# A change to a kernel

A Trainium2 kernel in raw Bass. Each change is traced through the code before it is run; then its result is given, and at the end why.

## The inputs

From the reference program:

~~~python
D_MODEL = 1024
BATCH = 1
SEQ = 256
DEPTH = 2
GRID_W = 64
N_MIXERS = 2
NORM_EPS = 1e-6
ROPE_THETA = 10000.0
RET_HEADS = 4
RET_DK = 256
RET_DV = 512
RET_QK = RET_HEADS * RET_DK
RET_V = RET_HEADS * RET_DV
RET_CHUNK = 128
ATT_HEADS = 8
ATT_KV_HEADS = 2
ATT_HD = 128
ATT_GROUP = ATT_HEADS // ATT_KV_HEADS
ATT_Q = ATT_HEADS * ATT_HD
ATT_KV = ATT_KV_HEADS * ATT_HD
Q_BLOCK = 128
D_FF = 2816
N_EXPERTS = 8
TOP_K = 2
D_FF_EXPERT = 3584
kernel_name = 'hybrid_retention_gqa_moe_adaln_encoder'
_drawn_inputs = setup_inputs
def setup_inputs(seed: int = 0) -> dict:
    key = jax.random.key(seed)
    ks = iter(jax.random.split(key, 40))
    D = D_MODEL
    def nrm(shape, scale):
        return jax.random.normal(next(ks), shape, jnp.float32) * scale
    def gain(n):
        return 1.0 + nrm((n,), 0.02)
    a = 5.0 + jnp.arange(RET_HEADS, dtype=jnp.float32)
    base_logit = jnp.log(2.0 ** a - 1.0)
    inp = {}
    inp['x'] = nrm((BATCH, SEQ, D), 1.0)
    inp['c'] = nrm((BATCH, D), 1.0)
    inp['l0_ada_w'] = nrm((D, 6 * D), 0.5 * D ** -0.5)
    inp['l0_ada_b'] = nrm((6 * D,), 0.01)
    inp['l0_norm1_g'] = gain(D)
    inp['l0_norm2_g'] = gain(D)
    inp['l0_ret_w_in'] = nrm((D, 2 * RET_QK + 2 * RET_V), D ** -0.5)
    inp['l0_ret_decay_logit'] = base_logit[None, :] + nrm((2, RET_HEADS), 0.01)
    inp['l0_ret_gn_g'] = gain(RET_V)
    inp['l0_ret_w_out'] = nrm((RET_V, D), RET_V ** -0.5)
    inp['l0_ffn_w_gate'] = nrm((D, D_FF), D ** -0.5)
    inp['l0_ffn_w_up'] = nrm((D, D_FF), D ** -0.5)
    inp['l0_ffn_w_down'] = nrm((D_FF, D), D_FF ** -0.5)
    inp['l1_ada_w'] = nrm((D, 6 * D), 0.5 * D ** -0.5)
    inp['l1_ada_b'] = nrm((6 * D,), 0.01)
    inp['l1_norm1_g'] = gain(D)
    inp['l1_norm2_g'] = gain(D)
    inp['l1_attn_w_qkv'] = nrm((D, ATT_Q + 2 * ATT_KV), D ** -0.5)
    inp['l1_attn_q_norm_g'] = gain(ATT_HD)
    inp['l1_attn_k_norm_g'] = gain(ATT_HD)
    inp['l1_attn_w_out'] = nrm((ATT_Q, D), ATT_Q ** -0.5)
    inp['l1_moe_w_router'] = nrm((D, N_EXPERTS), D ** -0.5)
    inp['l1_moe_b_router'] = nrm((N_EXPERTS,), 0.01)
    inp['l1_moe_w_gate'] = nrm((N_EXPERTS, D, D_FF_EXPERT), D ** -0.5)
    inp['l1_moe_w_up'] = nrm((N_EXPERTS, D, D_FF_EXPERT), D ** -0.5)
    inp['l1_moe_w_down'] = nrm((N_EXPERTS, D_FF_EXPERT, D), D_FF_EXPERT ** -0.5)
    inp['final_ada_w'] = nrm((D, 2 * D), 0.5 * D ** -0.5)
    inp['final_ada_b'] = nrm((2 * D,), 0.01)
    inp['final_norm_g'] = gain(D)
    return inp
def setup_inputs(seed=0):
    import zlib
    import numpy as np
    out = dict(_drawn_inputs(seed))
    spreads = {}
    factors = {'l0_ada_b': 3.97,
     'l0_norm1_g': 5.802,
     'l0_norm2_g': 5.995,
     'l0_ret_gn_g': 6.686,
     'l1_ada_b': 4.733,
     'l1_norm1_g': 8.0,
     'l1_norm2_g': 18.632,
     'l1_attn_q_norm_g': 8.0,
     'l1_attn_k_norm_g': 8.0,
     'l1_moe_b_router': 29.209,
     'final_ada_b': 4.39,
     'final_norm_g': 7.756}
    for name, (base, spread) in spreads.items():
        noise = np.random.default_rng([zlib.crc32(name.encode()), seed]).standard_normal(out[name].shape)
        drawn = base * np.exp(spread * noise) if base else spread * noise
        out[name] = jnp.asarray(drawn.astype(out[name].dtype))
    for name, factor in factors.items():
        out[name] = (out[name] * factor).astype(out[name].dtype)
    return out
~~~

## The kernel

This version passes the check below. Parts that the changes do not touch are left out, as marked.

~~~python
from contextlib import ExitStack
import numpy as np
import concourse.bass as bass
from concourse import mybir
P = 128
D = 1024
SEQ = 256
TT = SEQ // P
KT = D // P
GRID_W = 64
RH, RDK, RDV = 4, 256, 512
RQK, RV = RH * RDK, RH * RDV
W_IN = 2 * RQK + 2 * RV
AH, AKV, AHD = 8, 2, 128
QKV = (AH + 2 * AKV) * AHD
FF = 2816
E = 8
# ... lines 18 to 30 left out
CB = 512
U_RET = 0
N_IN = W_IN // CB
U_ROUT = U_RET + 2 * N_IN
FCH = 256
# ... lines 36 to 38 left out
QKV_ORDER = (2, 0, 1)
# ... lines 40 to 49 left out
AK = KT // 2
# ... lines 51 to 56 left out
HALF = D // 2
C_ID = 0
C_ONE = C_ID + P
# ... lines 60 to 67 left out
def shape_constants():
# ... lines 69 to 75 left out
    for n, cc, cs in ((64, C_RC, C_RS), (32, C_AC, C_AS)):
        fr = (np.float32(ROPE_THETA) ** (-np.arange(n, dtype=np.float32) * np.float32(2.0) / np.float32(2 * n))).astype(np.float32)
        for half in range(2):
            ang = (pos[half][:, None] * fr[None]).astype(np.float32)
            for t in range(TT):
                o = (t * 2 + half) * n
                c[:, cc + o:cc + o + n] = np.cos(ang[t * P:(t + 1) * P])
                c[:, cs + o:cs + o + n] = np.sin(ang[t * P:(t + 1) * P])
    c[:, C_EPS] = EPS
    j = np.arange(P)[:, None]
    i = np.arange(SEQ)[None]
    dist = np.zeros((P, 2, TT, SEQ), np.float32)
    for jt in range(TT):
        d = i - (j + jt * P)
# ... lines 90 to 100 stand in the diff
        top = [0]
        def at(name, shape, offset, dt=F32):
            return nc.alloc_sbuf_tensor_at(name, [P] + shape, dt, offset=base + 4 * offset)
        def sb(name, shape, dt=F32):
            o = top[0]
            n = int(np.prod(shape))
            top[0] = o + (n + 7) // 8 * 8
            return at(name, shape, o, dt)
        def sem(name):
            return ctx.enter_context(nc.semaphore(name))
        stage = sb("stage", [RING, UW])
        lo = at("lo", [RING, UW], 0, F32R)
        hi = sb("hi", [HRING, UW], F32R)
# ... lines 114 to 120 stand in the diff
        gn = at("gn", [RV], h_at)
# ... lines 122 to 130 stand in the diff
        rstd = sb("rstd", [TT])
        warm = sb("warm", [8])
        declog = sb("declog", [2 * RH])
        decexp = sb("decexp", [2 * RH])
        decln = sb("decln", [2 * RH])
        gstat = sb("gstat", [8, 6])
        gmv = sb("gmv", [8, 2])
# ... lines 138 to 141 left out
        R = top[0]
        KW = 256
        hT_hi = at("hT_hi", [KT, SEQ], R, F32R)
        hT_lo = at("hT_lo", [KT, SEQ], R + 8 * KW, F32R)
        squares1 = at("squares1", [TT, D], R)
        squares = at("squares", [TT, D], R + 28 * KW)
        pre_w = [at(f"pre_w{i}", [KT, 2, HALF], R + 32 * i * KW) for i in range(2)]
        proj = at("proj", [N_IN, TT, CB], R + 16 * KW)
        dec = at("dec", [2, TT * SEQ], R + 4 * KW)
        rqT = at("rqT", [2, 2, SEQ], R + 8 * KW)
# ... lines 152 to 157 stand in the diff
        faT_hi = at("faT_hi", [2, SEQ], R + 20 * KW, F32R)
        faT_lo = at("faT_lo", [2, SEQ], R + 22 * KW, F32R)
        oT_hi = at("oT_hi", [AH, SEQ], R, F32R)
        oT_lo = at("oT_lo", [AH, SEQ], R + 8 * KW, F32R)
# ... lines 162 to 196 left out
        bank = ctx.enter_context(nc.psum_tensor("bank", [P, 8, 512], F32))
        fin_dram = nc.dram_tensor("fin_rows", [1, 2 * D], F32, kind="Internal").ap()
        ident = cst[:, C_ID:C_ID + P]
        ones = cst[:, C_ONE:C_ONE + P]
# ... lines 201 to 204 left out
        hi_done = sem("hi_done")
        lo_done = sem("lo_done")
        w_used = sem("w_used")
# ... lines 208 to 227 stand in the diff
        c_act = sem("c_act")
        v_link = sem("v_link")
        s_link = sem("s_link")
        p_link = sem("p_link")
        b_zero = sem("b_zero")
        root_done = sem("root_done")
        scale_done = sem("scale_done")
        h_ready = sem("h_ready")
        tr_done = sem("tr_done")
        hT_hi_done = sem("hT_hi_done")
        hT_done = sem("hT_done")
# ... lines 239 to 317 left out
        def pre_sum(half):
            return hs[:, :, half * HALF:(half + 1) * HALF]
        def rows(w):
            return w.rearrange("(k p) n -> p k n", p=P)
        def bcast(v, n):
            return v.partition_broadcast(P)
        w_in_v, w_out_v = rows(l0_ret_w_in), rows(l0_ret_w_out)
        fg_v, fu_v, fd_v = rows(l0_ffn_w_gate), rows(l0_ffn_w_up), rows(l0_ffn_w_down)
        qkv_v, ao_v = rows(l1_attn_w_qkv), rows(l1_attn_w_out)
# ... lines 327 to 333 stand in the diff
            sp.sem_inc(w_used, RING)
            for i in range(2):
                sp.sem_inc(a_free[i], 1)
            sp.sem_inc(a_sum, 2)
            sp.sem_inc(a_out, 1)
# ... lines 339 to 344 stand in the diff
                dst_ap = stage[:, b % RING, :].rearrange("p (k n) -> p k n", k=nk)
                for ks in (slice(0, nk // 2), slice(nk // 2, nk)):
                    sp.dma_start(dst_ap[:, ks, :], src[:, ks, :]).then_inc(w_load[b % RING], 16)
            def load_pair(b, k0, cols, more=0):
                sp.wait_ge(w_used, b + more + 1)
                dst_ap = stage[:, b % RING, :].rearrange("p (k g n) -> p k g n", k=4, g=2)
                for g, wv in enumerate((fg_v, fu_v)):
                    sp.dma_start(dst_ap[:, :, g, :], wv[:, k0:k0 + 4, cols]).then_inc(w_load[b % RING], 16)
            def load_ada(c, half, w, bias, col, more=0):
                sp.wait_ge(a_free[half], c + 1 + more)
                sp.dma_start(ada_w[:, half], rows(w)[:, AK * half:AK * half + AK, bass.ds(col, AC)]).then_inc(a_load[half], 16)
                if half == 0:
                    sp.dma_start(ada_b[0:1, :], bias.unsqueeze(0)[:, bass.ds(col, AC)]).then_inc(a_load[half], 16)
            def load_pre(half, k):
                src = rows(l0_ada_w)[:, k, 0:2 * D].rearrange("p (s n) -> p s n", s=2)
                sp.dma_start(pre_w[half][:, k], src[:, :, half * HALF:(half + 1) * HALF]).then_inc(pre_load[half * KT + k], 16)
# ... lines 361 to 374 stand in the diff
            sp.dma_start(cst[:, C_TRI:C_N], consts[:, C_TRI:C_N]).then_inc(table_in, 16)
            sp.wait_ge(b_zero, 1)
            for u in range(4, 2 * N_IN):
                load_in(u)
                if 6 <= u < 6 + 2 * A_IN:
                    a = u - 6
                    load_ada(a // 2, a % 2, l0_ada_w, l0_ada_b, 2 * D + (a // 2) * AC)
            for k in range(8):
                n, kg = k // 4, k % 4
# ... lines 384 to 387 left out
            with sp.Fori(0, (N_FF - 1) // 2) as it:
                for q in range(2):
                    b = U_FF + 2 + 3 * q
                    cols = bass.ds(it * (2 * FCH) + (q + 1) * FCH, FCH)
# ... lines 392 to 397 left out
            for k in range(6):
                n, kg = QKV_ORDER[k // 2], k % 2
# ... lines 400 to 402 left out
            for k in range(4):
                kg, n = k // 2, k % 2
# ... lines 405 to 412 left out
            def load_down(e, b, kt, more):
                for g in range(2):
                    ks = bass.ds(kt + 2 * g, 2)
# ... lines 416 to 425 left out
            sp.wait_ge(r_meta, 1)
# ... lines 427 to 430 left out
            sp.wait_ge(stored, 32)
        @block.gpsimd
        def _(pool):
            nc.gpsimd.memset(ada_b[:, :], 0.0).then_inc(b_zero, 1)
            n_link = [0]
            def link(ins):
# ... lines 437 to 445 stand in the diff
                nc.gpsimd.tensor_tensor(ta, x1, co, ALU.mult)
                nc.gpsimd.tensor_tensor(tb, x2, si, ALU.mult)
                nc.gpsimd.tensor_tensor(tc, x1, si, ALU.mult)
                link(nc.gpsimd.tensor_tensor(x2, x2, co, ALU.mult))
# ... lines 450 to 456 stand in the diff
                for t in range(TT):
                    v = proj[:, q, t, :].rearrange("p (h f s i) -> p h f s i", h=2, f=2, s=2)
                    for f in range(2):
# ... lines 460 to 464 left out
            pool.dma_start(dst[:, :, :], dist.rearrange("p (s n) -> p s n", s=2)).then_inc(aux_in, 16)
            pool.wait_ge(aux_in, 48)
            for h in range(RH):
                pool.wait_ge(sg_done, h + 1)
                for t in range(TT):
                    g = proj[:, 8 + h, t, :]
                    nc.gpsimd.tensor_tensor(g, g, gn[:, h * RDV:(h + 1) * RDV], ALU.mult).then_inc(gate_done, 1)
            pool.wait_ge(arg_done, RH)
            pool.dma_start(normg[:, :], l0_norm2_g.partition_broadcast(P)).then_inc(g_in, 16)
            pool.wait_ge(scale_done, 2)
            pool.dma_start(normg[:, :], l1_norm1_g.partition_broadcast(P)).then_inc(g_in, 16)
            pool.wait_ge(scale_done, 3)
            pool.dma_start(again[:, 0, :], l1_attn_q_norm_g.partition_broadcast(P)).then_inc(aux_in, 16)
            pool.dma_start(again[:, 1, :], l1_attn_k_norm_g.partition_broadcast(P)).then_inc(aux_in, 16)
            pool.dma_start(wr[:, :, :], l1_moe_w_router.rearrange("(k p) e -> p k e", p=P)).then_inc(r_in, 16)
            pool.dma_start(brt[:, :], l1_moe_b_router.partition_broadcast(P)).then_inc(r_in, 16)
            pool.wait_ge(row_out, 16 * 4)
            pool.wait_ge(aux_in, 80)
            for n, tab in ((1, ktab), (0, qtab)):
                gain = again[:, n, :].rearrange("p (f s i) -> p f s i", f=2, s=2)
                for i, c0 in enumerate((C_AC, C_AS)):
                    for t in range(TT):
                        trig = cst[:, c0 + t * 64:c0 + (t + 1) * 64].rearrange("p (f i) -> p f i", f=2)
                        nc.gpsimd.tensor_tensor(tab[:, i, t, :].rearrange("p (f s i) -> p f s i", f=2, s=2), gain,
                                                trig.unsqueeze(2).to_broadcast([P, 2, 2, 32]), ALU.mult).then_inc(tab_done, 1)
            pool.wait_ge(tr_done, 12)
            pool.dma_start(normg[:, :], l1_norm2_g.partition_broadcast(P)).then_inc(g_in, 16)
            pool.wait_ge(resid, 3 * 4)
            pool.dma_start(mods[:, 0, 0, :], fin_dram[0, 0:D].partition_broadcast(P)).then_inc(row_in, 16)
            pool.dma_start(mods[:, 0, 1, :], fin_dram[0, D:2 * D].partition_broadcast(P)).then_inc(row_in, 16)
            pool.wait_ge(scale_done, 4)
            pool.dma_start(normg[:, :], final_norm_g.partition_broadcast(P)).then_inc(g_in, 16)
        @block.scalar
        def _(act):
            n_link = [0]
            def link(ins):
                n_link[0] += 1
                ins.then_inc(s_link, 1)
                act.wait_ge(s_link, n_link[0])
            def high(b, more=0, occ=0):
                act.wait_ge(w_load[b % RING], 32 * (b // RING + 1) + occ * 32)
                act.wait_ge(w_used, RING + b - HRING + 1 + more)
                nc.scalar.copy(hi[:, b % HRING, :], stage[:, b % RING, :]).then_inc(hi_done, 1)
            def ada_take(c, dst_ap, more=0):
                act.wait_ge(a_sum, 2 + c + 1 + more)
                nc.scalar.copy(dst_ap, bank[:, 3, :]).then_inc(a_out, 1)
            def mod_at(col):
                return mods[:, :, :, :].rearrange("p a b d -> p (a b d)")[:, bass.ds(col, AC)]
            def norm(s, after=(0, 0), tiles=(0, 1)):
# ... lines 514 to 521 left out
                for i, t in enumerate(tiles):
                    act.wait_ge(s_link, n_link[0] - len(tiles) + 1 + i)
                    nc.scalar.activation(root[:, t:t + 1], ssq[:, t:t + 1], ACT.Sqrt, scale=1.0 / D, bias=eps).then_inc(root_done, 1)
            def high_T(s, tiles=(0, 1)):
                for i in range(2 * tiles[0], 2 * tiles[-1] + 2):
                    act.wait_ge(tr_done, 4 * s + i + 1)
# ... lines 528 to 569 stand in the diff
                high(U_RET + u)
                if 6 <= u < 9 or 10 <= u < 2 * N_IN + 2 and u % 2 == 0:
                    take_chunk(cc)
                if u >= 11 and u % 2:
                    c = (u - 11) // 2
                    ada_take(c, mod_at(2 * D + c * AC))
                if u == 6:
                    act.wait_ge(aux_in, 32)
                    link(nc.scalar.activation(decexp[:, :], declog[:, :], ACT.Exp, scale=-1.0))
                    nc.scalar.activation(decln[:, :], decexp[:, :], ACT.Ln, bias=1.0).then_inc(ln_done, 1)
            def q_take(h):
# ... lines 581 to 583 left out
                nc.scalar.copy(rqT[:, h % 2], bank[:, 4, :].rearrange("p (k n) -> p k n", k=2)).then_inc(qT_done, 1)
            def decay(h):
                act.wait_ge(arg_done, h + 1)
                nc.scalar.activation(dec[:, h % 2], dec[:, h % 2], ACT.Exp, scale=-1.0).then_inc(dec_done, 1)
            def g_roots(half):
                act.wait_ge(mv_done, half + 1)
                i = slice(4 * half, 4 * half + 4)
                nc.scalar.activation(groot[:, i], gmv[:, i, 1], ACT.Sqrt, bias=eps).then_inc(groot_done, 1)
# ... lines 592 to 595 left out
            for h in range(RH):
                g = proj[:, 8 + h, :, :]
                if h == 0:
                    act.wait_ge(proj_out, 3 + N_IN)
                nc.scalar.activation(g, g, ACT.Silu).then_inc(sg_done, 1)
            def y_take(h):
                act.wait_ge(y_done, 2 * h + 2)
                act.wait_ge(st_done, 2 * h + 2)
                for t in range(TT):
                    nc.scalar.copy(proj[:, 4 + h, t, :], bank[:, (7, 2)[t], :]).then_inc(yraw_done, 1)
# ... lines 606 to 665 left out
            def qkv_take(i):
# ... lines 667 to 672 left out
                cols = AKV * AHD if i == 0 else 4 * AHD
# ... lines 674 to 684 left out
            def soft(h):
# ... lines 686 to 688 left out
                for t in range(TT):
                    ins = nc.scalar.activation(prob[:, h % 2, t, :], bank[:, 4 + h % 2, t * SEQ:(t + 1) * SEQ], ACT.Exp,
                                               bias=asm[:, h, 1, t:t + 1], scale=ahs[:, t, 3, h:h + 1],
# ... lines 692 to 816 left out
            for t in range(TT):
                act.wait_ge(h_ready, 2 * 4 + t + 1)
                act.dma_start(ov[:, t, :], hs[:, t, :]).then_inc(stored, 16)
            act.wait_ge(stored, 32)
        @block.vector
        def _(dve):
            n_link = [0]
            def link(ins):
                n_link[0] += 1
                ins.then_inc(v_link, 1)
                dve.wait_ge(v_link, n_link[0])
            def low(b, more=0):
                dve.wait_ge(hi_done, b + 1 + more)
                nc.vector.tensor_tensor(lo[:, b % RING, :], stage[:, b % RING, :],
                                        hi[:, b % HRING, :].bitcast(F32), ALU.subtract).then_inc(lo_done, 1)
            def ada(c, half, more=0):
# ... lines 833 to 835 left out
                acc = ada_acc[:, c % 2, :]
                for j in range(AK):
                    k = AK * half + j
                    ins = nc.vector.scalar_tensor_tensor(out=acc, in0=ada_w[:, half, j, :], scalar=cact[:, k:k + 1],
                                                         in1=acc if k else ada_b[:, :], op0=ALU.mult, op1=ALU.add)
                    if k < KT - 1:
                        ins.then_inc(a_step, 1)
                        dve.wait_ge(a_step, (KT - 1) * c + k + 1 + more * (KT - 1))
                    else:
                        ins.then_inc(a_acc, 1)
                        dve.wait_ge(a_acc, c + 1 + more)
                dve.sem_inc(a_free[half], 1)
            def scale(s, took):
                m = mods[:, s % 2]
                dve.wait_ge(g_in, 16 * (s + 1))
                if took:
                    dve.wait_ge(a_out, 1 + took)
                nc.vector.scalar_tensor_tensor(out=m[:, 1, :], in0=m[:, 1, :], scalar=1.0, in1=normg[:, :],
                                               op0=ALU.add, op1=ALU.mult).then_inc(scale_done, 1)
            def norm(s, after=(0, 0)):
                m = mods[:, s % 2]
                dve.wait_ge(scale_done, s + 1)
# ... lines 858 to 864 left out
                for t in range(TT):
                    if s == 0:
                        scaled(t)
                    dve.wait_ge(root_done, 2 * s + t + 1)
                    link(nc.vector.reciprocal(rstd[:, t:t + 1], root[:, t:t + 1]))
                    nc.vector.scalar_tensor_tensor(out=hs[:, t, :], in0=hs[:, t, :], scalar=rstd[:, t:t + 1],
                                                   in1=m[:, 0, :], op0=ALU.mult, op1=ALU.add).then_inc(h_ready, 1)
            def low_T(s, tiles=(0, 1)):
                for i in range(2 * tiles[0], 2 * tiles[-1] + 2):
                    dve.wait_ge(hT_hi_done, 4 * s + i + 1)
                    t, g = i // 2, i % 2
                    nc.vector.tensor_tensor(hT_lo[:, 4 * g:4 * g + 4, t * P:(t + 1) * P],
                                            bank[:, 4 + i, :].rearrange("p (k n) -> p k n", k=4),
                                            hT_hi[:, 4 * g:4 * g + 4, t * P:(t + 1) * P].bitcast(F32),
                                            ALU.subtract).then_inc(hT_done, 1)
            def residual(s, order, used):
                m = mods[:, s % 2, 2]
                for (n, t, src), u in zip(order, used):
                    cols = slice(n * CB, (n + 1) * CB)
                    if u is None:
                        dve.wait_ge(t0_done, s + 1)
                    else:
                        dve.wait_ge(w_used, RING + u)
# ... lines 888 to 951 stand in the diff
                if u < 6 + 2 * A_IN:
                    ada((u - 6) // 2, u % 2)
            def decay_arg(h):
                b = h % 2
                link(nc.vector.tensor_scalar(dec[:, b], dst[:, 0], decln[:, h:h + 1], None, ALU.mult))
                nc.vector.scalar_tensor_tensor(out=dec[:, b], in0=dst[:, 1], scalar=decln[:, RH + h:RH + h + 1],
                                               in1=dec[:, b], op0=ALU.mult, op1=ALU.add).then_inc(arg_done, 1)
# ... lines 959 to 979 left out
            def gate(i):
# ... lines 981 to 985 left out
                nc.vector.tensor_tensor(g, y, g, ALU.mult).then_inc(gated, 1)
            for h in range(RH):
                dve.wait_ge(sc_done, h + 1)
                dve.wait_ge(dec_done, h + 1)
                nc.vector.scalar_tensor_tensor(out=dec[:, h % 2], in0=bank[:, 6, :], scalar=float(RDK) ** -0.5,
                                               in1=dec[:, h % 2], op0=ALU.mult, op1=ALU.mult).then_inc(s_done, 1)
# ... lines 992 to 1008 left out
            def low_y(i):
# ... lines 1010 to 1012 left out
                nc.vector.tensor_tensor(yT_lo[:, 4 * h:4 * h + 4, t * P:(t + 1) * P],
                                        bank[:, 4 + i % 4, :].rearrange("p (k n) -> p k n", k=4),
                                        yT_hi[:, 4 * h:4 * h + 4, t * P:(t + 1) * P].bitcast(F32),
                                        ALU.subtract).then_inc(yT_done, 1)
# ... lines 1017 to 1149 left out
            def residual_tile(t):
                m = mods[:, 0, 2]
                for n in range(2):
                    cols = slice(n * CB, (n + 1) * CB)
# ... lines 1154 to 1255 left out
            def add(scats, e):
# ... lines 1257 to 1321 left out
            last = dve.value_load(meta[0:1, bass.ds(passes - 1, 1)], min_val=0, max_val=E - 1)
            for t in range(TT):
# ... lines 1324 to 1328 left out
                nc.vector.tensor_tensor(xs[:, t, :], xs[:, t, :], hs[:, t, :], ALU.add).then_inc(resid, 2)
            norm(4, (14, 16))
        @block.tensor
        def _(pe):
            mm = nc.tensor.matmul
            def ada_sum(c, more=0):
                pe.wait_ge(a_acc, c + 1 + more)
                pe.wait_ge(a_out, c + 1 + more)
                mm(bank[:, 3, :], ones, ada_acc[:, c % 2, :], start=True, stop=True).then_inc(a_sum, 1)
            def keep_busy(n, b):
                for _ in range(n):
                    mm(bank[:, b, 0:P], ones, ident, start=True, stop=True)
            def turn(s, tiles=(0, 1)):
                for i in range(2 * tiles[0], 2 * tiles[-1] + 2):
                    t, g = i // 2, i % 2
                    pe.wait_ge(h_ready, 2 * s + t + 1)
                    for k in range(4):
                        kt = 4 * g + k
                        ins = nc.tensor.transpose(bank[:, 4 + i, k * P:(k + 1) * P], hs[:, t, kt * P:(kt + 1) * P], ident)
                    ins.then_inc(tr_done, 1)
            def three(dst_ap, a_hi, a_lo, w_hi, w_lo, first, last):
                mm(dst_ap, a_hi, w_hi, start=first, stop=False)
                mm(dst_ap, a_hi, w_lo, start=False, stop=False)
                return mm(dst_ap, a_lo, w_hi, start=False, stop=last)
            def unit(b, nk, more=0):
                pe.wait_ge(lo_done, b + 1 + more)
# ... lines 1355 to 1366 stand in the diff
                    if tell and t == 0:
                        ins.then_inc(t0_done, 1)
                ins.then_inc(w_used, 1)
# ... lines 1370 to 1400 stand in the diff
                for n, bk in ((0, 4), (2, 5)):
                    if h:
                        pe.wait_ge(qT_done if n == 0 else kT_done, h)
# ... lines 1404 to 1430 left out
            pe.wait_ge(proj_out, 3 + N_IN)
# ... lines 1432 to 1450 left out
            for k in range(8):
                n, kg = k // 4, k % 4
# ... lines 1453 to 1468 left out
            def f_down(b, more, cc, first, last):
                pe.wait_ge(f_lo, cc + 1)
                h, l = unit(b, 2, more)
                for t in range(TT):
                    for n in range(2):
                        for k in range(2):
                            tok, cols = slice(t * P, (t + 1) * P), slice(n * CB, (n + 1) * CB)
# ... lines 1476 to 1495 left out
            def qkv_unit(k):
                i, kg = k // 2, k % 2
# ... lines 1498 to 1531 left out
            def ao_unit(k, t):
                kg, n = k // 2, k % 2
# ... lines 1534 to 1623 left out
            def e_down_step(b, more, n, first, last):
                pe.wait_ge(e_lo, n + 1)
                for g in range(2):
                    h, l = unit(b + g, 2, more)
                    for c2 in range(2):
                        for k in range(2):
                            cols = slice(c2 * CB, (c2 + 1) * CB)
# ... lines 1631 to 1633 left out
            def scatter(n):
                pe.wait_ge(dn_done, n)
                pe.wait_ge(put_done, n)
                for t in range(TT):
                    for n in range(2):
                        cols = slice(n * CB, (n + 1) * CB)
# ... lines 1640 to 1688 left out
_INS = ['x', 'c', 'l0_ada_w', 'l0_ada_b', 'l0_norm1_g', 'l0_norm2_g', 'l0_ret_w_in', 'l0_ret_decay_logit',
# ... lines 1690 to 1692 left out
        'final_ada_w', 'final_ada_b', 'final_norm_g']
def kernel(**inputs):
    import concourse.bacc as _bacc
    from concourse.bass_utils import run_bass_kernel_spmd as _run
# ... lines 1697 to 1702 stand in the diff
        args.append(nc.dram_tensor(f"in_{name}", a.shape, mybir.dt.from_np(a.dtype), kind="ExternalInput").ap())
    out = nc.dram_tensor("out_0", (1, SEQ, D), F32, kind="ExternalOutput").ap()
    encoder(nc, *args, out)
    r = _run(nc, [arrays], core_ids=[0])
    return r.results[0]["out_0"]
~~~

## The check

Each version is built for the chip and then run in the instruction-level simulator with its race detector on. The run must end, and the outputs must be finite and agree with the reference within bounds. A version can fail by a data race, a semaphore race, a deadlock, NaN or inf, wrong values, a read of memory that it has not written, or a refusal by the build. The simulator fills memory that was never written with NaN and refuses most reads of bytes that still belong to an earlier tile.

## Change 1, to the kernel above

~~~diff
--- before.py
+++ after.py
@@ -90,11 +90,11 @@
         dist[:, 0, jt] = np.maximum(d, 0)
         dist[:, 1, jt] = np.maximum(-d, 0)
     return c, dist.reshape(P, -1)
-def encoder(nc, x, c, l0_ada_w, l0_ada_b, l0_norm1_g, l0_norm2_g, l0_ret_w_in, l0_ret_decay_logit,
+def encoder(nc, x, l0_ada_w, l0_ada_b, l0_norm2_g, l0_ret_w_in, l0_ret_decay_logit,
             l0_ret_gn_g, l0_ret_w_out, l0_ffn_w_gate, l0_ffn_w_up, l0_ffn_w_down, l1_ada_w, l1_ada_b,
             l1_norm1_g, l1_norm2_g, l1_attn_w_qkv, l1_attn_q_norm_g, l1_attn_k_norm_g, l1_attn_w_out,
             l1_moe_w_router, l1_moe_b_router, l1_moe_w_gate, l1_moe_w_up, l1_moe_w_down,
-            final_ada_w, final_ada_b, final_norm_g, consts, dist, out):
+            final_ada_w, final_ada_b, final_norm_g, consts, dist, columns, out):
     ctx = ExitStack()
     with ctx:
         base = (nc.sbuf_base + 31) // 32 * 32
@@ -114,7 +114,11 @@
         ada_w = sb("ada_w", [2, AK, AC])
         ada_b = sb("ada_b", [AC])
         ada_acc = sb("ada_acc", [2, AC])
+        mods_at = top[0]
         mods = sb("mods", [2, 3, D])
+        vecs = at("vecs", [4, KT], mods_at)
+        pm = at("pm", [4, KT], mods_at + 4 * KT)
+        xr = at("xr", [TT, D], mods_at + 3 * D)
         xs = sb("xs", [TT, D])
         h_at = top[0]
         hs = sb("hs", [TT, D])
@@ -122,9 +126,9 @@
         g_at = top[0]
         normg = sb("normg", [D])
         ropet = at("ropet", [3, 256], g_at)
+        xT1 = at("xT1", [AK, SEQ], g_at)
         dst = at("dst", [2, TT * SEQ], g_at)
         cst = sb("cst", [C_N])
-        ccol = sb("ccol", [KT])
         cact = sb("cact", [KT])
         ssq = sb("ssq", [TT])
         root = sb("root", [TT])
@@ -152,6 +156,7 @@
         rkT = at("rkT", [2, 2, SEQ], R + 12 * KW)
         yT_hi = at("yT_hi", [2 * KT, SEQ], R + 16 * KW, F32R)
         yT_lo = at("yT_lo", [2 * KT, SEQ], R + 32 * KW, F32R)
+        yT = at("yT", [AK, SEQ], R + 28 * KW)
         finrow = at("finrow", [AC], R + 62 * KW)
         fsil = at("fsil", [TT, FCH], R + 16 * KW)
         fact = at("fact", [TT, FCH], R + 18 * KW)
@@ -208,20 +213,23 @@
         a_load = [sem(f"a_load{i}") for i in range(2)]
         a_free = [sem(f"a_free{i}") for i in range(2)]
         pre_load = [sem(f"pre_load{i}") for i in range(2 * KT)]
-        pre_bias = sem("pre_bias")
         p_step = sem("p_step")
         p_acc = sem("p_acc")
         p_sum = sem("p_sum")
-        p_out = sem("p_out")
-        p_ready = sem("p_ready")
-        p_zero = sem("p_zero")
+        p_col = sem("p_col")
+        p_rstd = sem("p_rstd")
+        xr_done = sem("xr_done")
+        xr_tr = sem("xr_tr")
+        xT1_out = sem("xT1_out")
+        h0_hi = sem("h0_hi")
+        h0_done = sem("h0_done")
         table_in = sem("table_in")
         a_acc = sem("a_acc")
         a_step = sem("a_step")
         a_sum = sem("a_sum")
         a_out = sem("a_out")
         const_in = sem("const_in")
-        x_in = sem("x_in")
+        x_in = [sem(f"x_in{t}") for t in range(TT)]
         c_in = sem("c_in")
         g_in = sem("g_in")
         aux_in = sem("aux_in")
@@ -327,7 +335,8 @@
         mg_v = l1_moe_w_gate.rearrange("e (k p) n -> e p k n", p=P)
         mu_v = l1_moe_w_up.rearrange("e (k p) n -> e p k n", p=P)
         md_v = l1_moe_w_down.rearrange("e (k p) n -> e p k n", p=P)
-        PRE_BANK = (4, 7, 7, 3)
+        XT_BANK = (5, 3)
+        COL_BANK = (4, 3)
         block = ctx.enter_context(nc.Block())
         @block.sync
         def _(sp):
@@ -339,6 +348,12 @@
             sp.sem_inc(proj_out, 3)
             sp.sem_inc(moe_add, TT)
             sp.sem_inc(scat, 1)
+            sp.sem_inc(g_in, 16)
+            sp.sem_inc(scale_done, 1)
+            sp.sem_inc(h_ready, TT)
+            sp.sem_inc(tr_done, 4)
+            sp.sem_inc(hT_hi_done, 4)
+            sp.sem_inc(hT_done, 4)
             def load(b, src, more=0):
                 sp.wait_ge(w_used, b + more + 1)
                 nk = src.shape[1]
@@ -361,14 +376,17 @@
             def load_in(u):
                 cc, kg = in_unit(u)
                 load(U_RET + u, w_in_v[:, 4 * kg:4 * kg + 4, cc * CB:(cc + 1) * CB])
-            sp.dma_start(ccol[:, :], c.rearrange("a (k p) -> p (a k)", p=P), allow_slow_non_contiguous=True).then_inc(c_in, 16)
+            sp.dma_start(vecs[:, :, :], columns.rearrange("p (a k) -> p a k", k=KT)).then_inc(c_in, 16)
+            xv = x.rearrange("a (t p) d -> p (a t) d", p=P)
+            for t in range(TT):
+                sp.dma_start(xs[:, t, :], xv[:, t, :]).then_inc(x_in[t], 16)
+            load_pre(0, 0)
             sp.dma_start(cst[:, 0:C_TRI], consts[:, 0:C_TRI]).then_inc(const_in, 16)
-            xv = x.rearrange("a (t p) d -> p (a t) d", p=P)
-            for k in range(KT):
+            for k in range(1, KT):
                 load_pre(0, k)
-            sp.dma_start(xs[:, :, :], xv).then_inc(x_in, 16)
             load_in(0)
-            for u, ks in ((1, range(0, 4)), (2, range(4, 6)), (3, range(6, 8))):
+            load_in(1)
+            for u, ks in ((2, range(0, 2)), (3, range(2, 8))):
                 for k in ks:
                     load_pre(1, k)
                 load_in(u)
@@ -437,9 +455,8 @@
                 n_link[0] += 1
                 ins.then_inc(p_link, 1)
                 pool.wait_ge(p_link, n_link[0])
-            pool.dma_start(normg[:, :], l0_norm1_g.partition_broadcast(P)).then_inc(g_in, 16)
             pool.dma_start(declog[:, :], l0_ret_decay_logit.rearrange("a b -> (a b)").partition_broadcast(P)).then_inc(aux_in, 16)
-            pool.wait_ge(tr_done, 4)
+            pool.wait_ge(p_sum, 2)
             pool.dma_start(gn[:, :], l0_ret_gn_g.partition_broadcast(P)).then_inc(aux_in, 16)
             def rotate(x1, x2, co, si, shape, tmp, last):
                 ta, tb, tc = (t.rearrange(shape[0], **shape[1]) for t in tmp)
@@ -450,7 +467,7 @@
                 nc.gpsimd.tensor_tensor(x1, ta, tb, ALU.subtract)
                 ins = nc.gpsimd.tensor_tensor(x2, x2, tc, ALU.add)
                 link(ins)
-            pool.wait_ge(scale_done, 1)
+            pool.wait_ge(h0_done, 2 * AK)
             pool.wait_ge(table_in, 16)
             for q in range(4):
                 pool.wait_ge(proj_out, 3 + q + 1)
@@ -528,42 +545,44 @@
                     t, g = i // 2, i % 2
                     nc.scalar.copy(hT_hi[:, 4 * g:4 * g + 4, t * P:(t + 1) * P],
                                    bank[:, 4 + i, :].rearrange("p (k n) -> p k n", k=4)).then_inc(hT_hi_done, 1)
-            act.wait_ge(p_zero, 1)
-            act.dma_start(mods[0:1, 1, 0:2, :], l0_ada_b[0:2 * D].rearrange("(a s d) -> a s d", a=1, s=2)).then_inc(pre_bias, 16)
             act.wait_ge(c_in, 16)
-            nc.scalar.activation(cact[:, :], ccol[:, :], ACT.Silu).then_inc(c_act, 1)
+            nc.scalar.activation(cact[:, :], vecs[:, 0, :], ACT.Silu).then_inc(c_act, 1)
             act.wait_ge(const_in, 16)
             nc.scalar.activation(warm[:, 0:1], eps, ACT.Sqrt)
-            act.wait_ge(x_in, 16)
             for t in range(TT):
+                act.wait_ge(x_in[t], 16)
                 nc.scalar.activation(bank[:, 5:7, :].rearrange("p b n -> p (b n)"), xs[:, t, :], ACT.Square,
                                      accum_out=ssq[:, t:t + 1]).then_inc(s_link, 1)
                 n_link[0] += 1
                 act.wait_ge(s_link, n_link[0])
                 nc.scalar.activation(root[:, t:t + 1], ssq[:, t:t + 1], ACT.Sqrt, scale=1.0 / D, bias=eps).then_inc(root_done, 1)
-            def shift_take(half):
-                act.wait_ge(p_sum, 2 * half + 2)
-                nc.scalar.copy(mods[:, 0, 0, half * HALF:(half + 1) * HALF], bank[:, 3, :]).then_inc(p_out, 1)
+            for t in range(TT):
+                act.wait_ge(p_rstd, t + 1)
+                nc.scalar.activation(xr[:, t, :], xs[:, t, :], ACT.Copy, scale=rstd[:, t:t + 1]).then_inc(xr_done, 1)
+            act.wait_ge(xr_tr, 1)
+            for n, b in enumerate((3, 7)):
+                nc.scalar.copy(xT1[:, 2 * n:2 * n + 2, :], bank[:, b, :].rearrange("p (k n) -> p k n", k=2)).then_inc(xT1_out, 1)
+            def xT_half(half, k):
+                return xT1[:, k, :] if half else bank[:, XT_BANK[0] + k // 2, (k % 2) * SEQ:(k % 2 + 1) * SEQ]
             def high_pre(half):
-                for t in range(TT):
-                    i = 2 * half + t
-                    act.wait_ge(tr_done, i + 1)
-                    nc.scalar.copy(hT_hi[:, 4 * half:4 * half + 4, t * P:(t + 1) * P],
-                                   bank[:, PRE_BANK[i], :].rearrange("p (k n) -> p k n", k=4)).then_inc(hT_hi_done, 1)
+                act.wait_ge(p_col, half + 1)
+                act.wait_ge(xT1_out, 2)
+                for k in range(AK):
+                    j = AK * half + k
+                    nc.scalar.activation(hT_hi[:, j, :], xT_half(half, k), ACT.Identity, scale=pm[:, 1, j:j + 1],
+                                         bias=pm[:, 0, j:j + 1]).then_inc(h0_hi, 1)
             PAIRS = [(0, 1), (2, 4), (5, 6)]
             def take_chunk(cc):
                 act.wait_ge(w_used, RING + U_RET + in_ends(cc) + 1)
                 for t in range(TT):
                     ins = nc.scalar.copy(proj[:, cc, t, :], bank[:, PAIRS[cc % 3][t], :])
                 ins.then_inc(proj_out, 1)
-            shift_take(0)
             high(U_RET)
             high_pre(0)
-            for u in range(1, 5):
+            for u in range(1, 4):
                 high(U_RET + u)
-            shift_take(1)
             high_pre(1)
-            for u in range(5, 2 * N_IN + 3):
+            for u in range(4, 2 * N_IN + 3):
                 cc = u // 2 - 2 if u >= 10 else u - 6
                 if u == 2 * N_IN + 2:
                     take_chunk(N_IN - 1)
@@ -888,64 +907,62 @@
                     link(nc.vector.tensor_tensor(hs[:, t, cols], src, m[:, cols], ALU.mult))
                     nc.vector.tensor_tensor(xs[:, t, cols], xs[:, t, cols], hs[:, t, cols], ALU.add).then_inc(resid, 1)
             def pre(half, ks):
-                dve.wait_ge(pre_bias, 16)
                 acc = pre_sum(half)
                 for k in ks:
                     dve.wait_ge(pre_load[half * KT + k], 16)
-                    bias = mods[:, 1, 0:2, half * HALF:(half + 1) * HALF]
-                    ins = nc.vector.scalar_tensor_tensor(out=acc, in0=pre_w[half][:, k], scalar=cact[:, k:k + 1],
-                                                         in1=acc if k else bias, op0=ALU.mult, op1=ALU.add)
+                    if k == 0:
+                        ins = nc.vector.tensor_scalar(acc, pre_w[half][:, k], cact[:, k:k + 1], None, ALU.mult)
+                    else:
+                        ins = nc.vector.scalar_tensor_tensor(out=acc, in0=pre_w[half][:, k], scalar=cact[:, k:k + 1],
+                                                             in1=acc, op0=ALU.mult, op1=ALU.add)
                     if k < KT - 1:
                         ins.then_inc(p_step, 1)
                         dve.wait_ge(p_step, (KT - 1) * half + k + 1)
                     else:
                         ins.then_inc(p_acc, 1)
-            def norm_pre(half):
-                cols = slice(half * HALF, (half + 1) * HALF)
-                m = mods[:, 0]
-                dve.wait_ge(g_in, 16)
-                dve.wait_ge(p_sum, 2 * half + 1)
-                ins = nc.vector.scalar_tensor_tensor(out=m[:, 1, cols], in0=bank[:, 7, :], scalar=1.0, in1=normg[:, cols],
-                                                     op0=ALU.add, op1=ALU.mult)
-                if half:
-                    ins.then_inc(scale_done, 1)
-                    dve.wait_ge(scale_done, 1)
-                else:
-                    link(ins)
-                dve.wait_ge(p_sum, 2 * half + 2)
-                for t in range(TT):
-                    link(nc.vector.tensor_tensor(hs[:, t, cols], xs[:, t, cols], m[:, 1, cols], ALU.mult))
-                    if half == 0:
-                        dve.wait_ge(root_done, t + 1)
-                        link(nc.vector.reciprocal(rstd[:, t:t + 1], root[:, t:t + 1]))
-                    dve.wait_ge(p_out, half + 1)
-                    nc.vector.scalar_tensor_tensor(out=hs[:, t, cols], in0=hs[:, t, cols], scalar=rstd[:, t:t + 1],
-                                                   in1=m[:, 0, cols], op0=ALU.mult, op1=ALU.add).then_inc(h_ready if half else p_ready, 1)
-            def low_pre(half):
-                for t in range(TT):
-                    i = 2 * half + t
-                    dve.wait_ge(hT_hi_done, i + 1)
-                    nc.vector.tensor_tensor(hT_lo[:, 4 * half:4 * half + 4, t * P:(t + 1) * P],
-                                            bank[:, PRE_BANK[i], :].rearrange("p (k n) -> p k n", k=4),
-                                            hT_hi[:, 4 * half:4 * half + 4, t * P:(t + 1) * P].bitcast(F32),
-                                            ALU.subtract).then_inc(hT_done, 1)
-            nc.vector.memset(mods[:, 1, 0:2, :], 0.0).then_inc(p_zero, 1)
+            def columns_pre(half):
+                b, ks = COL_BANK[half], slice(AK * half, AK * half + AK)
+                dve.wait_ge(p_sum, half + 1)
+                nc.vector.tensor_tensor(pm[:, 0, ks], bank[:, b, 0:AK], vecs[:, 2, ks], ALU.add)
+                link(nc.vector.scalar_tensor_tensor(out=pm[:, 2, ks], in0=bank[:, b, AK:2 * AK], scalar=1.0,
+                                                    in1=vecs[:, 3, ks], op0=ALU.add, op1=ALU.add))
+                nc.vector.tensor_tensor(pm[:, 1, ks], pm[:, 2, ks], vecs[:, 1, ks], ALU.mult).then_inc(p_col, 1)
+                dve.wait_ge(p_col, half + 1)
+            def full_pre(half, k):
+                j = AK * half + k
+                src = xT1[:, k, :] if half else bank[:, XT_BANK[0] + k // 2, (k % 2) * SEQ:(k % 2 + 1) * SEQ]
+                link(nc.vector.tensor_scalar(yT[:, k, :], src, pm[:, 1, j:j + 1], pm[:, 0, j:j + 1], ALU.mult, ALU.add))
+            def low_pre(half, k):
+                j = AK * half + k
+                dve.wait_ge(h0_hi, j + 1)
+                nc.vector.tensor_tensor(hT_lo[:, j, :], yT[:, k, :], hT_hi[:, j, :].bitcast(F32),
+                                        ALU.subtract).then_inc(h0_done, 1)
             dve.wait_ge(c_act, 1)
-            pre(0, range(KT))
-            dve.wait_ge(x_in, 16)
-            norm_pre(0)
-            low_pre(0)
+            pre(0, range(0, 1))
+            for t in range(TT):
+                dve.wait_ge(root_done, t + 1)
+                ins = nc.vector.reciprocal(rstd[:, t:t + 1], root[:, t:t + 1])
+                ins.then_inc(p_rstd, 1)
+            pre(0, range(1, KT))
+            columns_pre(0)
+            full_pre(0, 0)
+            full_pre(0, 1)
             low(U_RET)
-            pre(1, range(0, 4))
+            low_pre(0, 0)
+            low_pre(0, 1)
+            for k in (2, 3):
+                full_pre(0, k)
+                low_pre(0, k)
             low(U_RET + 1)
-            pre(1, range(4, 6))
+            pre(1, range(0, 2))
             low(U_RET + 2)
-            pre(1, range(6, 8))
-            low(U_RET + 3)
-            norm_pre(1)
-            low_pre(1)
-            low(U_RET + 4)
-            low(U_RET + 5)
+            pre(1, range(2, 8))
+            columns_pre(1)
+            for k in range(AK):
+                full_pre(1, k)
+                low_pre(1, k)
+            for u in range(3, 6):
+                low(U_RET + u)
             dve.wait_ge(table_in, 16)
             for u in range(6, 2 * N_IN):
                 low(U_RET + u)
@@ -1355,12 +1372,16 @@
                 h = hi[:, b % HRING, :].rearrange("p (k n) -> p k n", k=nk)
                 l = lo[:, b % RING, :].rearrange("p (k n) -> p k n", k=nk)
                 return h, l
-            def product(b, more, nk, k0, lhs_hi, lhs_lo, dsts, first, last, hT_from=None, tell=False):
+            def product(b, more, nk, k0, lhs_hi, lhs_lo, dsts, first, last, hT_from=None, tell=False, each=None, between=None):
                 h, l = unit(b, nk, more)
                 for t, dst_ap in enumerate(dsts):
+                    if t and between is not None:
+                        between()
                     if hT_from is not None:
                         pe.wait_ge(hT_done, 4 * hT_from + 2 * t + k0 // 4 + 1)
                     for k in range(nk):
+                        if t == 0 and each is not None:
+                            pe.wait_ge(each, k0 + k + 1)
                         tok = slice(t * P, (t + 1) * P)
                         ins = three(dst_ap, lhs_hi[:, k0 + k, tok], lhs_lo[:, k0 + k, tok], h[:, k, :], l[:, k, :],
                                     first and k == 0, last and k == nk - 1)
@@ -1370,31 +1391,33 @@
             pe.wait_ge(const_in, 16)
             def sum_pre(half):
                 pe.wait_ge(p_acc, half + 1)
-                mm(bank[:, 7, :], ones, pre_sum(half)[:, 1, :], start=True, stop=True).then_inc(p_sum, 1)
-                mm(bank[:, 3, :], ones, pre_sum(half)[:, 0, :], start=True, stop=True).then_inc(p_sum, 1)
-            def turn_pre(half):
-                for t in range(TT):
-                    pe.wait_ge(h_ready if half else p_ready, t + 1)
-                    for k in range(4):
-                        kt = 4 * half + k
-                        ins = nc.tensor.transpose(bank[:, PRE_BANK[2 * half + t], k * P:(k + 1) * P],
-                                                  hs[:, t, kt * P:(kt + 1) * P], ident)
-                    ins.then_inc(tr_done, 1)
+                for j in range(2 * AK):
+                    ins = mm(bank[:, COL_BANK[half], j:j + 1], pre_sum(half)[:, j // AK, (j % AK) * P:(j % AK + 1) * P],
+                             ones[:, 0:1], start=True, stop=True)
+                ins.then_inc(p_sum, 1)
+            def turn_x():
+                for t in range(TT):
+                    pe.wait_ge(xr_done, t + 1)
+                    for k in range(KT):
+                        b = ((5, 6), (3, 7))[k // AK][k % AK // 2]
+                        o = (k % 2) * SEQ + t * P
+                        ins = nc.tensor.transpose(bank[:, b, o:o + P], xr[:, t, k * P:(k + 1) * P], ident)
+                ins.then_inc(xr_tr, 1)
+            def sum_second():
+                pe.wait_ge(xT1_out, 2)
+                sum_pre(1)
             PAIRS = [(0, 1), (2, 4), (5, 6)]
-            keep_busy(36, 0)
+            keep_busy(8, 0)
+            turn_x()
+            keep_busy(24, 0)
             sum_pre(0)
-            turn_pre(0)
-            pe.wait_ge(hT_done, 2)
+            keep_busy(8, 0)
             for u in range(2 * N_IN):
                 cc, kg = in_unit(u)
-                if u == 3:
-                    sum_pre(1)
-                    turn_pre(1)
-                    pe.wait_ge(hT_done, 4)
                 if kg == 0 and u >= 6:
                     pe.wait_ge(proj_out, cc + 1)
                 product(U_RET + u, 0, 4, 4 * kg, hT_hi, hT_lo, [bank[:, PAIRS[cc % 3][t], :] for t in range(TT)],
-                        kg == 0, kg == 1)
+                        kg == 0, kg == 1, each=h0_done if u in (0, 3) else None, between=sum_second if u == 2 else None)
                 if u >= 8 and u % 2 == 0:
                     ada_sum((u - 8) // 2)
             def turn_qk(h):
@@ -1697,6 +1720,8 @@
     nc = _bacc.Bacc("TRN2", target_bir_lowering=False, num_devices=1)
     given = {name: np.ascontiguousarray(inputs[name]) for name in _INS}
     given["consts"], given["dist"] = shape_constants()
+    first = [given.pop("c"), given.pop("l0_norm1_g"), given["l0_ada_b"][0:2 * D]]
+    given["columns"] = np.ascontiguousarray(np.concatenate([v.reshape(-1, P).T for v in first], axis=1))
     arrays, args = {}, []
     for name, a in given.items():
         arrays[f"in_{name}"] = a
~~~

### Trace

**1. Hunks, in order.**
- Signature: `c` and `l0_norm1_g` leave, `columns` enters before `out`.
- SBUF: `vecs`, `pm` and `xr` overlay `mods`; `xT1` overlays `normg`/`dst`; `yT` sits at R+28*KW; `ccol` goes.
- Semaphores: `pre_bias`, `p_out`, `p_ready`, `p_zero` go; `p_col`, `p_rstd`, `xr_*`, `xT1_out`, `h0_*` come; `x_in` becomes a list.
- SP: seeds for `g_in`, `scale_done`, `h_ready`, `tr_done`, `hT_hi_done`, `hT_done`; new load order.
- Pool: waits `p_sum` 2, then `h0_done` 8.
- ACT: `xr`, the `xT1` copy, new `high_pre`. DVE: `columns_pre`, `full_pre`, `low_pre`.
- PE: column sums in banks 4 and 3, `turn_x` in 5, 6, 3, 7, `each`/`between` in `product`.
- Host: builds `columns`.

**2. Arguments and columns.** After the two pops the dictionary runs x, ada_w, ada_b, norm2_g and so on, then consts, dist, columns, as the signature does. `v.reshape(-1, P).T` gives 8, 8 and 16 columns, 32 in all. As `[4, KT]`: row 0 is c, 1 the gain, 2 the shift bias, 3 the scale bias. `columns_pre` adds row 2 to the shift and row 3 plus 1.0 to the scale, then multiplies by row 1. The algebra holds.

**3. mods overlays.** `vecs` takes words 0..31, `pm` 32..63, `xr` 3D..5D. The first `ada_take` into xr's bytes is c=2, at u=15. ACT passed `act.wait_ge(xr_tr, 1)` long before, and that increment sits on the last transpose; matmuls complete in program order. Layer-0 chunks start at word 2D, so `pm` is untouched by them.

**4. xT1.** It has 4*256 = 1024 words, equal to `normg`. Its writer is ACT. Its readers are ACT `high_pre(1)` and DVE `full_pre(1, k)`. Pool uses `ropet` there after `pool.wait_ge(h0_done, 2 * AK)`. The eighth `h0_done` follows `h0_hi` 8 and every linked `full_pre`, so all readers are finished. The old norm1 DMA into these bytes is gone. DVE has no direct wait on `xT1_out`, but its `p_sum` 2 comes from `sum_second`, which starts with `pe.wait_ge(xT1_out, 2)`.

**5. yT, hT and pre_w.** `pre_w[0]` spans R..R+32KW, 4KW per k, and `yT` is its k=7. `full_pre(0, 0)` follows `p_sum` 1, which follows `p_acc` 1, the end of the k=7 read. `hT_hi` and `hT_lo` lie over k=0..3, and ACT's write there waits for `p_col` 1. `proj[:, 3]` at R+28KW is written at u=10, after PE has used all eight `h0_done`.

**6. hs and gn.** `pre_sum` lives in `hs`; `gn` overlays all of it. Would gn land on a live sum? `p_sum` is now incremented once per half, and 2 means both halves were consumed. Pool's wait orders it.

**7. First trips of pre.** k=0 is a `tensor_scalar` with no bias, which writes the accumulator whole. `p_step` runs 1..7 for half 0 and 8..14 for half 1, matching `(KT - 1) * half + k + 1`. The reciprocals between k=0 and k=1 need `root_done`, which ACT gives after `x_in[t]` and `const_in`, neither depending on DVE beyond nothing at all. ACT then waits `p_rstd` 1, 2, both supplied.

**8. Column matmuls.** For j=5, half 0: lhsT is `pre_sum[:, 1, 128:256]`, rhs `ones[:, 0:1]`, output [128, 1] at column 5. This is scale, block 1, and `in0=bank[:, b, AK:2 * AK]` reads it as such. Each has `start=True` and none accumulates, so clearing the bank's bits costs nothing.

**9. Transposes.** k=3, t=1: bank 6, offset 256+128. `xT_half(0, 3)` reads bank 6, 256:512. k=6: bank 7, offset 0; the copy `enumerate((3, 7))` puts bank 7 in xT1 rows 2..3, so k=2 of half 1 is right. ACT's Square junk in banks 5 and 6 precedes `xr_done` on the same engine.

**10. PE banks.** `in_unit` is left out; `take_chunk` timing implies cc 0, 1, 2 for u=0..2 and again for u=3..5. u=0 writes banks 0, 1 and waits `h0_done` 1..4. u=1 writes 2 and 4; the column sums in 4 were read before `p_col` 1. u=2 writes 5 and 6; both readers ended by `h0_done` 4. Between its tiles `sum_pre(1)` writes bank 3, copied out under `xT1_out` 2. u=3 waits `h0_done` 5..8, which covers the DVE read of bank 3 before `ada_sum` at u=8.

**11. Deadlock.** PE inside u=2 needs `p_acc` 2. DVE reaches it after `low(2)`, needing `hi_done` 3. SP queues half-1 rows 2..7 before `load_in(3)` with no wait on later units. ACT's `high(3)` waits `RING + 4 - HRING`, at most what unit 2 supplies if HRING is at least 1; DVE's half-1 sum does not need `high(3)`. Then `p_sum` 2, `p_col` 2, `high_pre(1)`, `low_pre(1)`, `low(3)`, u=3. No cycle is found. ACT at u=6 waits `aux_in` 32, whose gn DMA needs only `p_sum` 2.

**12. Seeds.** `scale(1)` needs `g_in` 32 = 16 seeded + one DMA; the next DMA waits `scale_done` 2. `turn(1)` needs `h_ready` 3 = 2 + 1; `high_T(1)` needs `tr_done` 5 = 4 + 1; `low_T(1)` needs `hT_hi_done` 5. All seeds equal the dropped increments, and every threshold needs the full sum. The Trainium skill's DMA page asks that a DMA semaphore be 0 at its first DMA use, and `g_in` is not ordered to be. In value the waits still mean the right DMA.

**13. Two readers of banks 5 and 6.** After `p_col` 1, DVE's `full_pre(0, 0)` reads bank 5 while ACT's `high_pre(0)` may read it too; only `low_pre` waits for `h0_hi`. No semaphore separates those reads. The Trainium skill's PSUM page counts read against read on one bank and quadrant as a collision. No bytes change, though, so it is no conflict of data; it is a fault only if the detector tests reads against reads by bank. This stays open.

**14. Operands.** ACT Identity takes [P,1] scale and bias. DVE has at most one PSUM tensor input everywhere. Outputs in F32R are subtracted from the fp32 `yT`, giving a true low part. Copy with a pointer scale is a plain multiply.

**15. Weighing.** Ordering, layout and counts close on printed lines. The riskiest new write is unit 2 into banks 5 and 6, closed by `pe.wait_ge(each, k0 + k + 1)` in unit 0. The remaining risks are step 13's simultaneous reads, which would be B, and the seeded `g_in`. Since neither changes a value, the forecast is a pass, held with moderate confidence.

Verdict before the run: it passes the check (chance of passing: 64 in 100).

### Result

The version failed with a data race.

~~~text
PsumBankConflict: PSUM bank conflict (core 0): Activation READ(bank) and the earlier DVE READ(bank) both use PSUM bank 5, partitions 0-31, and nothing orders them: the earlier instruction is DVE instruction #14 and engine Activation is only synchronized with DVE instructions through #13.
Prior Instruction I-1874 : DVE TensorScalarPtr wait:S[p_col]>=1 out=[dt.float32@yT_93_set:[[1024, 128], [1, 256]]] in=[dt.float32@bank_set+2560:[[4096, 128], [1, 256]], dt.float32@pm_57_set+8:[[32, 128], [1, 1]], dt.float32@pm_57_set:[[32, 128], [1, 1]]] op0=AluOpType.mult reverse0=False op1=AluOpType.add reverse1=False apply_transpose=False is_tensor_scalar_addr=False is_scalar_tensor_tensor=False is_tensor_tensor_scan=False negate_second_output=False  update:S[v_link]++1
Current Instruction I-972 : ACT Activation wait:S[xT1_out]>=2 out=[dt.float32r@hT_hi_81_set:[[2048, 128], [1, 256]]] in=[dt.float32@bank_set+2560:[[4096, 128], [1, 256]], dt.float32@pm_57_set:[[32, 128], [1, 1]], dt.float32@pm_57_set+8:[[32, 128], [1, 1]], 0] func=ActivationFunctionType.Identity  update:S[h0_hi]++1
~~~

## Trying a fix

Step 13 found this: `full_pre(0, 0)`, DVE instruction #14, and `high_pre(0)`'s Identity both read PSUM bank 5, while Activation knows DVE only through #13. Bank 6 repeats it for k=2 and 3. DVE must wait for both Activation reads of each bank, counted by `h0_hi`.

~~~diff
--- before.py
+++ after.py
@@ -930,4 +930,6 @@
                 dve.wait_ge(p_col, half + 1)
             def full_pre(half, k):
+                if half == 0:
+                    dve.wait_ge(h0_hi, 2 * (k // 2) + 2)
                 j = AK * half + k
                 src = xT1[:, k, :] if half else bank[:, XT_BANK[0] + k // 2, (k % 2) * SEQ:(k % 2 + 1) * SEQ]
~~~

Waits for `h0_hi` 2 and 4 put both Activation reads of banks 5 and 6 before DVE's reads. `high_pre(0)` needs `p_col` 1, already given by `columns_pre(0)`, and unit 0's load, so no cycle forms. Half 1 reads `xT1` in SBUF. Later `h0_hi` increments follow the counted ones on Activation. The risk is a second fault beyond this point, in the seeded semaphores or left-out lines. Chance of passing: 80 in 100.

The patched version stopped with an error in the simulator.

~~~text
RuntimeError: Attempt to update semaphore #148 g_in in software dma but it must start at 0 and instead its value is 16
~~~

### A second try, on top of the first

The bank conflict no longer shows; a second fault that it hid now does. Semaphore #148 `g_in` must be 0 when a software DMA first updates it, but its value is 16. The change added `sp.sem_inc(g_in, 16)` to replace the dropped `l0_norm1_g` load. Pool's first remaining `g_in` DMA, the `l0_norm2_g` load after `arg_done`, therefore meets the seed. Step 12 named this rule and passed over it. Four `normg` loads remain, giving 16, 32, 48 and 64 for `scale(1)` to `scale(4)`, while `scale` waits for `16 * (s + 1)`. The repair has to drop the seed and lower that wait to `16 * s`, together. The other counts that the change seeds on SP, from `scale_done` to `hT_done`, are raised by compute instructions in the printed lines, so they can stay.

~~~diff
--- before.py
+++ after.py
@@ -349,5 +349,4 @@
             sp.sem_inc(moe_add, TT)
             sp.sem_inc(scat, 1)
-            sp.sem_inc(g_in, 16)
             sp.sem_inc(scale_done, 1)
             sp.sem_inc(h_ready, TT)
@@ -867,5 +866,5 @@
             def scale(s, took):
                 m = mods[:, s % 2]
-                dve.wait_ge(g_in, 16 * (s + 1))
+                dve.wait_ge(g_in, 16 * s)
                 if took:
                     dve.wait_ge(a_out, 1 + took)
~~~

Every `g_in` update now comes from a Pool DMA starting at 0, and `scale(s)` waits for exactly the first s loads. The loads after the first stay held by `scale_done` 2, 3 and 4, counted with its own seed, so no early increment can stand in. A left-out wait on `g_in` with the old total would deadlock, but `scale` is likely the only reader. A further hidden fault late in the run remains possible. Chance of passing: 84 in 100.

The patched version passed the check.

The run confirms both halves together: no bank conflict is reported and `g_in` starts at 0; it was not run on a chip. The waits cure the conflict and give up the overlap of the two engines' reads within one bank, while DVE may still read bank 5 as ACT reads bank 6. That `scale` is the only reader of `g_in` was a guess at left-out lines; the pass agrees with it. The wait for bank 6 was not tested alone.

## Why change 1 failed

The rule that decides the case comes from the message and the Trainium skill's PSUM page: two engines may not access one bank and quadrant at once, reads included. In the passing kernel `low_pre` waited for `hT_hi_done` before it touched the bank that ACT had copied.

A chip would be harmed if the reads coincide: that page measured ScalarE-read with VectorE-read raising `PSUM_COLLISION`, with wrong data for the readers.

The second fault rests on the message, in line with the skill's DMA page: a semaphore must be 0 when a software DMA first updates it. Before the change, the first update of `g_in` was a DMA's own.

The trace in hindsight. Step 13 found the exact pair and left it open, but discounted it: "No bytes change, though, so it is no conflict of data". That assumed two reads are harmless, although the step had just cited the page that counts them as a collision. The same page says that colliding readers mostly get wrong data. Step 13's "it is a fault only if the detector tests reads against reads by bank" is false for the same reason: the collision is one of the chip. Step 15's "neither changes a value" repeats the error, and its "Ordering, layout and counts close on printed lines" is false, since nothing orders the two reads.

Step 10's "both readers ended by `h0_done` 4" is true towards PE, but it does not order the readers against each other.

Step 12 was right that the waits still mean the right DMA, but the start value is a condition of its own, and the first try's run stopped on it. The first try weighed "the seeded semaphores" as a risk and left this one in. In the patched version the seed is gone and the threshold is lowered with it.

To carry over. When a change lets two engines use the same PSUM bank and quadrant, check that one engine's access waits for the other's; two reads count as a conflict. When a dropped DMA's increment is replaced by a seed, check whether a software DMA (one that Pool issues) still updates that semaphore: if so, lower the waits instead.
